# A change to a kernel

A Trainium2 kernel in raw Bass. Each change is traced through the code before it is run; then its result is given, and at the end why.

## The inputs

From the reference program:

~~~python
D_MODEL = 1024
BATCH = 1
SEQ = 128
DEPTH = 2
DEC_BATCH = 1
DEC_SEQ = 2048
PAST_LEN = 256
GRID_W = 64
N_MIXERS = 2
N_ATTN_LAYERS = (DEPTH + 1) // 2
N_MLSTM_LAYERS = DEPTH // 2
HEAD_DIM = 64
N_HEADS = D_MODEL // HEAD_DIM
N_KV_HEADS = N_HEADS // 4
GROUP = N_HEADS // N_KV_HEADS
WINDOW = 128
QBLK = 128
KWIN = QBLK + 2 * WINDOW
ROPE_BASE = 10000.0
ATTN_Q_DIM = N_HEADS * HEAD_DIM
ATTN_KV_DIM = N_KV_HEADS * HEAD_DIM
ATTN_IN_DIM = 2 * ATTN_Q_DIM + 2 * ATTN_KV_DIM
M_HEADS = 8
M_HD = D_MODEL // M_HEADS
M_DIM = M_HEADS * M_HD
M_CHUNK = 64
M_IN_DIM = 5 * M_DIM + 4 * M_HEADS
EPS = 1e-6
kernel_name = 'hybrid_dit_swa_mlstm_step'
_drawn_inputs = setup_inputs
def setup_inputs(seed: int = 0) -> dict:
    key = jax.random.key(seed)
    ks = jax.random.split(key, 24)
    def nrm(k, shape, s):
        return s * jax.random.normal(k, shape, dtype=jnp.float32)
    D = D_MODEL
    i_bias = nrm(ks[19], (N_MLSTM_LAYERS, 2, M_HEADS), 0.1)
    f_bias = 3.0 + nrm(ks[20], (N_MLSTM_LAYERS, 2, M_HEADS), 0.5)
    b_gates = jnp.stack([i_bias[:, 0], f_bias[:, 0], i_bias[:, 1], f_bias[:, 1]], axis=1).reshape(N_MLSTM_LAYERS, 4 * M_HEADS)
    return {
        'x_prompt': nrm(ks[0], (BATCH, SEQ, D), 1.0),
        'x_sample': nrm(ks[1], (DEC_BATCH, DEC_SEQ, D), 1.0),
        'cache_k': nrm(ks[2], (DEC_BATCH, N_ATTN_LAYERS, PAST_LEN, N_KV_HEADS, HEAD_DIM), 1.0),
        'cache_v': nrm(ks[3], (DEC_BATCH, N_ATTN_LAYERS, PAST_LEN, N_KV_HEADS, HEAD_DIM), 1.0),
        'state_C': nrm(ks[4], (DEC_BATCH, N_MLSTM_LAYERS, 2, M_HEADS, M_HD, M_HD), 0.5),
        'state_n': nrm(ks[5], (DEC_BATCH, N_MLSTM_LAYERS, 2, M_HEADS, M_HD), 0.5),
        'state_m': nrm(ks[6], (DEC_BATCH, N_MLSTM_LAYERS, 2, M_HEADS), 0.5),
        'c': nrm(ks[7], (DEC_BATCH, D), 1.0),
        'c_ctx': nrm(ks[8], (D,), 1.0),
        'attn_norm_w': 1.0 + nrm(ks[9], (N_ATTN_LAYERS, D), 0.02),
        'attn_ada_w': nrm(ks[10], (N_ATTN_LAYERS, D, 3 * D), 0.5 * D ** -0.5),
        'attn_ada_b': nrm(ks[11], (N_ATTN_LAYERS, 3 * D), 0.02),
        'attn_w_in': nrm(ks[12], (N_ATTN_LAYERS, D, ATTN_IN_DIM), D ** -0.5),
        'attn_sink': nrm(ks[13], (N_ATTN_LAYERS, N_HEADS), 0.5),
        'attn_w_out': nrm(ks[14], (N_ATTN_LAYERS, ATTN_Q_DIM, D), ATTN_Q_DIM ** -0.5),
        'mlstm_norm_w': 1.0 + nrm(ks[15], (N_MLSTM_LAYERS, D), 0.02),
        'mlstm_ada_w': nrm(ks[16], (N_MLSTM_LAYERS, D, 3 * D), 0.5 * D ** -0.5),
        'mlstm_ada_b': nrm(ks[17], (N_MLSTM_LAYERS, 3 * D), 0.02),
        'mlstm_w_in': nrm(ks[18], (N_MLSTM_LAYERS, D, M_IN_DIM), D ** -0.5),
        'mlstm_b_gates': b_gates,
        'mlstm_w_out': nrm(ks[21], (N_MLSTM_LAYERS, M_DIM, D), M_DIM ** -0.5),
        'final_norm_w': 1.0 + nrm(ks[22], (D,), 0.02),
    }
def setup_inputs(seed=0):
    import zlib
    import numpy as np
    out = dict(_drawn_inputs(seed))
    spreads = {}
    factors = {'state_m': 11.548,
     'attn_norm_w': 2.898,
     'attn_sink': 64.0,
     'final_norm_w': 21.443,
     'cache_k': 8.0,
     'cache_v': 8.0,
     'state_C': 3.294,
     'state_n': 3.922}
    for name, (base, spread) in spreads.items():
        noise = np.random.default_rng([zlib.crc32(name.encode()), seed]).standard_normal(out[name].shape)
        drawn = base * np.exp(spread * noise) if base else spread * noise
        out[name] = __import__('jax').numpy.asarray(drawn.astype(out[name].dtype))
    for name, factor in factors.items():
        out[name] = (out[name] * factor).astype(out[name].dtype)
    return out
~~~

## The kernel

This version passes the check below. Parts that the changes do not touch are left out, as marked.

~~~python
import math
from contextlib import ExitStack
import concourse.bass as bass
from concourse import mybir
F32 = mybir.dt.float32
F32R = mybir.dt.float32r
BF16 = mybir.dt.bfloat16
ALU = mybir.AluOpType
ACT = mybir.ActivationFunctionType
AX = mybir.AxisListType
ds = bass.ds
P = 128
D = 1024
KT = D // P
SAMPLE = 2048
NS = SAMPLE // P
CTX = NS
NT = NS + 1
T = NT * P
PAST = 256
HD = 64
# ... lines 22 to 29 left out
KLAT = PAST
# ... lines 31 to 61 left out
def settle(E, eng):
    eng.sem_inc(E.s_tick, 1)
def first_stage(E, s_first_lo):
    nc = E.nc
    tiles_only, gate_take, columns, late = (Shelf(nc, E.attn_where + x) for x in (0, 18432, 22528, 32000))
    sem = lambda n: E.semaphore(n)
# ... lines 68 to 70 left out
    s_exp, s_silu, s_sel, s_vec, s_vecs = (sem(x) for x in (
        "cond_exp", "cond_silu", "row_sum_selector", "vec_turned", "vec_copied"))
    s_ck, s_ckt, s_ckc, s_cko = (sem(x) for x in ("ck_loaded", "ck_turned", "ck_copied", "ck_stored"))
    s_ada = [sem(f"ada_loaded{j}") for j in range(6)]
    s_prod, s_row, s_gsum, s_grow, s_gst, s_turned, s_mod = (sem(x) for x in (
# ... lines 76 to 79 left out
    s_sq, s_std, s_rs, s_xn, s_tp, s_ha, s_hd, s_hi, s_lo = (sem(x) for x in (
# ... lines 81 to 85 left out
    htmp = [columns(f"htmp{j}", [P, KT, P]) for j in range(2)]
    pair = [E.arena[:, 3:7, :].rearrange("p a (b m) -> p (a b) m", m=512), late("ada1", [P, KT, 512])[:, :, :]]
    unborn = [t[:, :, x * P:(x + 4) * P] for t in (E.h_full, E.h_hi_full) for x in (8, 12)]
    ada = pair + unborn + [pair[j] for j in (0, 1, 0, 1, 1, 1)]
# ... lines 90 to 92 left out
    vecs = columns("vecs", [P, 48])
    sel = columns("sel", [P, 2])
    rows = [E.arena[:, 7, j * 512:(j + 1) * 512] for j in range(2)]
# ... lines 96 to 103 left out
    xb = own + unwritten + own + [spot] + own[0:2]
    ckt = E.h_hi_full[:, :, CTX * P:T].rearrange("p (h x) t -> p h x t", x=2)
    modps, vecps = [E.bank[0][:, 480 + j * 2 * KT:480 + (j + 1) * 2 * KT] for j in range(2)], E.bank[6]
    row_bank = lambda n: E.bank[2 + n % 2] if n < 4 else E.bank[2]
    hbank = [E.bank[4:6], E.bank[6:8]]
    x_src = lambda n: E.a["x_prompt"][0] if n == CTX else E.x_tile(n)
    cond_of = lambda n: 1 if n == CTX else 0
# ... lines 111 to 116 stand in the diff
                   8: [(1, 0, 0, 2)], 9: [(1, 0, 2, 7)], 10: [(1, 0, 7, 8), (1, 1, 0, 2)], 11: [(1, 1, 2, 6)],
                   12: [(1, 1, 6, 8)], 13: [(2, None, 0, 3)], 14: [(2, None, 3, 8)]}
    def load_chunk(sp, n):
        layer, c = n // 6, n % 6
# ... lines 121 to 127 stand in the diff
        sp.wait_ge(s_tp, n - 9 if n < 14 else n - 4)
        load_tile(sp, n)
    def load_bias(sp, layer):
        b = E.a["attn_ada_b"] if layer == 0 else E.a["mlstm_ada_b"]
        for r in range(2):
            sp.dma_start(gbias[layer][r:r + 1, :], b[:, 2 * D:3 * D]).then_inc(s_bias, 16)
    def sync(sp):
# ... lines 135 to 171 left out
    def load_mask(sp):
        sp.dma_start(E.wmask[:, :], E.a["window_mask"]).then_inc(s_wmask, 16)
    def sync_last(sp):
        sp.wait_ge(s_grow, 4)
        sp.dma_start(E.gates_dram[1], grow[1]).then_inc(s_gst, 16)
        sp.wait_ge(s_gst, 32)
# ... lines 178 to 183 stand in the diff
            pool.wait_ge(s_xn, min(n + 3, NT))
# ... lines 185 to 191 stand in the diff
                pool.tensor_copy(w_hi[:, :, :], raw[:, :, :]).then_inc(s_whi, 1)
    def scalar(act):
        with nc.allow_non_contiguous_dma(reason="short vectors"):
            act.dma_start(cnd[:, 0, :], E.a["c"].rearrange("a (p k) -> p (a k)", k=KT)).then_inc(s_cond, 16)
            act.dma_start(cnd[:, 1, :], E.a["c_ctx"].rearrange("(p k) -> p k", k=KT)).then_inc(s_cond, 16)
            act.dma_start(E.ident[:, :], E.a["ident"]).then_inc(s_ident, 16)
# ... lines 198 to 202 left out
        act.activation(cnd_e[:, :, :], cnd[:, :, :], ACT.Exp, scale=-1.0).then_inc(s_exp, 1)
        def stats(n):
# ... lines 205 to 207 left out
            act.activation(std[:, n:n + 1], ss[:, n:n + 1], ACT.Sqrt, bias=E.eps[:, 0:1], scale=1.0 / D).then_inc(s_std, 1)
        load_tile(act, 0)
        def copy_rows(n):
            act.wait_ge(s_prod, n + 1)
            if is_gate(n - 2):
                act.wait_ge(s_gsum, gate_no(n - 2) + 1)
            else:
                act.wait_ge(s_turned, turn_no(n - 2) + 1)
            act.copy(rows[n % 2][:, :], row_bank(n)[:, :]).then_inc(s_row, 1)
        def cached_keys(x):
# ... lines 218 to 236 stand in the diff
                copy_rows(CHUNK_BEHIND[n + 1])
            if n in (3, 4):
                cached_keys(n - 3)
        return copy_rows
    def vector(dve):
        dve.memset(silu[:, :, :], 0.0).then_inc(s_silu, 1)
# ... lines 243 to 245 left out
        dve.tensor_scalar(cnd_e[:, :, :], cnd_e[:, :, :], 1.0, None, ALU.add).then_inc(s_silu, 1)
# ... lines 247 to 249 left out
        dve.tensor_tensor(silu[:, :, 0:2].rearrange("p k c -> p c k"), cnd[:, :, :], cnd_e[:, :, :], ALU.mult).then_inc(s_silu, 1)
        dve.wait_ge(s_ident, 16)
        dve.tensor_reduce(sel[:, :], E.ident[:, :].rearrange("p (g r) -> p r g", g=4)[:, 0:2, :], AX.X, ALU.add).then_inc(s_sel, 1)
# ... lines 253 to 255 left out
        def scaled(n):
            reciprocal(n)
            dve.wait_ge(s_rs, n + 1)
            dve.tensor_scalar(xb[n], xb[n], rs[:, n:n + 1], None, ALU.mult).then_inc(s_xn, 1)
        def copy_rows(n):
            dve.wait_ge(s_prod, n + 1)
            if n >= 2:
                if is_gate(n - 2):
                    dve.wait_ge(s_gsum, gate_no(n - 2) + 1)
                else:
                    dve.wait_ge(s_turned, turn_no(n - 2) + 1)
            dve.tensor_copy(rows[n % 2][:, :], row_bank(n)[:, :]).then_inc(s_row, 1)
        def gate_row(n):
            layer = n // 6
            dve.wait_ge(s_gsum, gate_no(n) + 1)
# ... lines 271 to 315 stand in the diff
                scaled(n + 2)
            if n == 1:
                dve.wait_ge(s_whi, 1)
                dve.tensor_tensor(w_lo[:, :, :], raw[:, :, :], w_hi[:, :, :], ALU.subtract).then_inc(s_first_lo, 2)
            if n in (5, 8):
                gate_row(4 if n == 5 else 5)
        low_part(NT - 1)
        return copy_rows, gate_row, mods
    def turn_of(pe, n):
        layer, c = n // 6, n % 6
        pe.wait_ge(s_row, n + 1)
        if is_gate(n):
# ... lines 328 to 341 stand in the diff
                pe.wait_ge(s_grow, gate_no(n - 1) + 1)
# ... lines 343 to 348 stand in the diff
        ins.then_inc(s_prod, 1)
    def tensor(pe, first_keys):
        chunk, turn = (lambda n: chunk_of(pe, n)), (lambda n: turn_of(pe, n))
        def transposes(n):
            pe.wait_ge(s_xn, n + 1)
            if n >= 2:
                pe.wait_ge(s_ha, n - 1)
                pe.wait_ge(s_hd, n - 1)
            for k in range(KT):
                last = pe.transpose(hbank[n % 2][k // 4][:, (k % 4) * P:(k % 4 + 1) * P],
                                    xb[n][:, k * P:(k + 1) * P], E.ident[:, :])
            last.then_inc(s_tp, 1)
# ... lines 361 to 367 left out
        pe.wait_ge(s_vecs, 1)
# ... lines 369 to 376 left out
        for t in range(2, NT):
# ... lines 378 to 392 left out
            for g, part, k0, k1 in KEYS_BEHIND.get(t, ()):
                first_keys(g, k0, k1, part)
            if t in CHUNK_BEHIND:
                chunk(CHUNK_BEHIND[t])
    S = Env()
    S.sync, S.sync_ropes, S.sync_last, S.load_chunk, S.load_bias, S.load_mask = sync, sync_ropes, sync_last, load_chunk, load_bias, load_mask
    S.gpsimd, S.scalar, S.vector, S.tensor, S.chunk_of, S.turn_of = gpsimd, scalar, vector, tensor, chunk_of, turn_of
    S.s_prod = s_prod
    S.s_lo, S.s_ha, S.s_hd, S.s_mod, S.s_grow, S.s_gst = s_lo, s_ha, s_hd, s_mod, s_grow, s_gst
    return S
class Projection:
    def __init__(self, E, ctx, tag, blocks_per_iter, buffers=None):
        nc = E.nc
        self.E, self.B = E, blocks_per_iter
        sb = lambda n, s, d=F32: ctx.enter_context(nc.sbuf_tensor(f"{tag}_{n}", s, d))
        sem = lambda n: E.semaphore(f"{tag}_{n}")
# ... lines 409 to 411 left out
        self.s_hi = sem("w_hi_ready")
        self.s_lo = sem("w_lo_ready")
        self.s_used = sem("w_first_half_used")
        self.s_unit = sem("unit_done")
    def sp_load(self, sp, n, pieces):
        sp.wait_ge(self.s_lo, at(n * 2))
        settle(self.E, sp)
# ... lines 419 to 421 left out
    def pool_hi(self, pool, n, loads):
        pool.wait_ge(self.s_raw, at(loads * 16))
        for half in range(2):
# ... lines 425 to 428 left out
            settle(self.E, pool)
            k = slice(4 * half, 4 * half + 4)
            pool.tensor_copy(self.hi[:, k, :], self.raw[:, k, :]).then_inc(self.s_hi, 1)
    def act_hi(self, act, n, loads):
        act.wait_ge(self.s_raw, at(loads * 16))
        for half in range(2):
# ... lines 435 to 438 left out
            k = slice(4 * half, 4 * half + 4)
            act.copy(self.hi[:, k, :], self.raw[:, k, :]).then_inc(self.s_hi, 1)
    def dve_lo(self, dve, n, halves=(0, 1)):
        for half in halves:
            dve.wait_ge(self.s_hi, at(n * 2 + half + 1))
            k = slice(4 * half, 4 * half + 4)
            dve.tensor_tensor(self.lo[:, k, :], self.raw[:, k, :], self.hi[:, k, :],
                              ALU.subtract).then_inc(self.s_lo, 1)
    def pe_unit(self, pe, n, g, bank):
        self.pe_slices(pe, n, g, bank, 0, KT)
    def pe_slices(self, pe, n, g, bank, k0, k1, tiles=None):
        E = self.E
        first, end = GROUPS[g]
        t0, t1 = tiles or (first, end)
        tok = slice(t0 * P, t1 * P)
        out = bank[:, (t0 - first) * P:(t1 - first) * P]
        for k in range(k0, k1):
            if g == 0 and k % 4 == 0:
                pe.wait_ge(self.s_lo, at(n * 2 + k // 4 + 1))
            pe.matmul(out, self.lo[:, k, :], E.h_hi[:, k, tok], start=(k == 0), stop=False)
            pe.matmul(out, self.hi[:, k, :], E.h_lo[:, k, tok], start=False, stop=False)
            ins = pe.matmul(out, self.hi[:, k, :], E.h_hi[:, k, tok], start=False, stop=(k == KT - 1))
            if g == NG - 1 and k == 3:
                ins.then_inc(self.s_used, 1)
        if k1 == KT and t1 == end:
# ... lines 464 to 467 left out
def phase_attn(E):
    nc = E.nc
    SWAP = [(p + 16) % 32 for p in range(32)]
    with ExitStack() as ctx:
        sem = lambda n: E.semaphore(n)
        sb = Shelf(nc, E.attn_where)
        split = lambda name, at0, cols: nc.alloc_sbuf_tensor_at(name, [P, cols], F32R, offset=at0)
# ... lines 475 to 499 left out
        J = Projection(E, ctx, "attn", 5, E.first_w)
# ... lines 501 to 517 left out
        E.og_tile = lambda t, j: t[:, :, (NT - 1 - j) * P:(NT - j) * P]
        early_raw = [E.og_tile(E.h_full, n)[:, 0:KT - 1, :] for n in range(2)]
        early_hi, early_lo = ([E.og_tile(t, n) for n in range(2)] for t in (E.h_hi, E.h_lo))
        s_ogl, s_ohi, s_ewhi, s_eogl, s_ewlo = (sem(x) for x in (
            "early_og_loaded", "early_og_hi", "early_w_hi", "early_og_lo", "early_w_lo"))
        E.w_order = (1, 2, 0, 3, 4, 5, 6, 7)
# ... lines 524 to 539 left out
        PAIRED = 8
# ... lines 541 to 543 left out
        def turned_half(slot, half):
            if slot < PAIRED:
                return E.bank[4 + half][:, slot * HD:(slot + 1) * HD]
            at0 = (slot - PAIRED) * P + half * HD
            return E.bank[7][:, at0:at0 + HD]
# ... lines 549 to 556 left out
        def keys_part(i):
            if i == NG:
                return slice(0, PAST)
            t0, wl, wc = lat_ctx(i)
            return slice(KLAT + t0, KLAT + t0 + wl)
        queries_part = lambda i: slice(i * 512, i * 512 + 512)
# ... lines 563 to 574 left out
        E.count_from_one = count_from_one
        S = first_stage(E, J.s_lo)
        with nc.Block() as block:
            @block.sync
            def _(sp):
# ... lines 580 to 616 left out
                for kv in range(NKV):
# ... lines 618 to 622 left out
                    if kv == 0:
                        sp.wait_ge(S.s_gst, 16)
# ... lines 625 to 675 left out
            def _(pool):
                S.gpsimd(pool)
                pool.sem_inc(J.s_hi, 2)
                def head(kv, last):
                    rope = 0
                    for m, kind in enumerate(kinds):
                        if kind == "g":
                            sub = m // 2 - 1
                            bbase = kv * (2 * NT) + sub * NT
                            def sink_less_max(b):
# ... lines 686 to 688 left out
                                pool.tensor_tensor(sarg[:, b % 2, :], negm[:, b % 2, :],
                                                   sink[:, kv * 4 + 2 * sub:kv * 4 + 2 * sub + 2], ALU.add).then_inc(s_sarg, 1)
                            def scale(r):
# ... lines 692 to 696 left out
                                pool.tensor_tensor(g, g, shuf, ALU.mult).then_inc(s_scaled, 1)
# ... lines 698 to 722 left out
                        for g in range(NG):
# ... lines 724 to 733 left out
                            pool.tensor_tensor(o, o, turned, ALU.add).then_inc(s_rope, 1)
# ... lines 735 to 738 left out
            def _(act):
# ... lines 740 to 744 left out
                for kv in range(NKV):
# ... lines 746 to 761 left out
                    if kv == 0:
                        act.wait_ge(S.s_gst, 16)
# ... lines 764 to 774 left out
                    if kv == 0:
                        act.wait_ge(S.s_prod, 12)
# ... lines 777 to 787 left out
                    for sub in range(2):
# ... lines 789 to 805 left out
                        def exponential(b, hh):
# ... lines 807 to 810 left out
                            act.activation(x, x, ACT.Exp, bias=negm[:, b % 2, hh:hh + 1], scale=-1.0,
# ... lines 812 to 816 left out
                        def gate_tanh(g):
# ... lines 818 to 821 left out
                            act.activation(gth[g % 2][:, 0:w], unit_bank(kv, 2, g)[:, 0:w], ACT.Tanh, scale=0.5).then_inc(s_gth, 1)
# ... lines 823 to 847 left out
            def _(dve):
                copy_rows, gate_row, mods = S.vector(dve)
                dve.wait_ge(s_ready, 1)
                def rope_unit(kv, rope, m, rows, dst, off, req, g):
# ... lines 852 to 858 left out
                    settle(E, dve)
                    dve.stream_shuffle(shuf_of(kv, rope)[0:rows, 0:wl], bank[0:rows, 0:wl], SWAP).then_inc(s_shuf, 1)
                    dve.wait_ge(s_cs[b], at(kv * (16 * (8 - b)) + 16 * (rope // 2 + 1)))
                    ins = dve.tensor_tensor(dst[0:rows, off + t0:off + t0 + wl], bank[0:rows, 0:wl],
                                            cs[b][0:rows, 0, 0:wl], ALU.mult)
# ... lines 864 to 867 left out
                def head(kv, last):
# ... lines 869 to 871 left out
                    dve.tensor_scalar(nsk, sink[:, kv * 4:kv * 4 + 4].rearrange("p (a b) -> p a b", a=2), -1.0, None, ALU.mult).then_inc(s_nk, 1)
                    for m, kind in enumerate(kinds):
# ... lines 874 to 876 left out
                        def softmax_max(w):
# ... lines 878 to 883 left out
                            settle(E, dve)
# ... lines 885 to 887 left out
                            dve.tensor_tensor_reduce(x, y, window(b),
                                                     scale=-(HD ** -0.5), scalar=nsk[:, sub, hh:hh + 1],
                                                     op0=ALU.add, op1=ALU.min,
# ... lines 891 to 898 left out
                        def denominators(b):
# ... lines 900 to 902 left out
                            dve.tensor_tensor(den[:, p, :], rsum[:, p, :], esink[:, p, :], ALU.add).then_inc(s_den, 1)
# ... lines 904 to 910 left out
                        def gate(b):
# ... lines 912 to 917 left out
                            if b < LONE:
                                dve.scalar_tensor_tensor(g, weighted, 0.5, g, ALU.mult, ALU.mult).then_inc(s_og, 1)
                                return
                            dve.scalar_tensor_tensor(g, spread, 0.5, g, ALU.mult, ALU.mult).then_inc(s_gr, 1)
                            dve.wait_ge(s_gr, at((kv * 2 + sub) * (NT - LONE) + b - LONE + 1))
                            dve.tensor_tensor(g, weighted, g, ALU.mult).then_inc(s_og, 1)
                        def keys_low(i):
                            c = keys_part(i)
                            dve.wait_ge(s_khi, at(kv * (NG + 1) + i + 1))
                            dve.tensor_tensor(k_lo[:, c], kT[:, c], k_hi[:, c], ALU.subtract).then_inc(s_klo, 1)
                        def queries_low(i):
                            c = queries_part(i)
                            dve.wait_ge(s_qhi, at((kv * 2 + sub) * QPARTS + i + 1))
                            dve.tensor_tensor(q_lo[:, c], qT[:, c], q_hi[:, c], ALU.subtract).then_inc(s_qlo, 1)
                        def ungated(g):
# ... lines 933 to 935 left out
                            dve.scalar_tensor_tensor(gT[:, t0 * P:t1 * P], gth[g % 2][:, 0:w], 1.0, unit_bank(kv, m, g)[:, 0:w],
                                                     ALU.add, ALU.mult).then_inc(s_release, 1)
                        for g in range(NG):
                            t0, t1 = GROUPS[g]
                            w = (t1 - t0) * P
                            tok = slice(t0 * P, t1 * P)
# ... lines 942 to 945 left out
                            if kind == "kv":
# ... lines 947 to 956 left out
                                if kv == 0 and g == 1:
                                    mods(1)
# ... lines 959 to 978 left out
                            else:
# ... lines 980 to 985 left out
                                if g == 0 and m == 2:
                                    dve.wait_ge(s_vT, at(kv * 4 + 4))
                                    dve.wait_ge(s_nk, at(kv + 1))
                                    if kv == 0:
                                        dve.wait_ge(S.s_gst, 32)
# ... lines 991 to 999 left out
                        for s in range(1, NT + 3):
# ... lines 1001 to 1013 left out
                            if s in (11, NT - 1) and last and m == 4:
                                n = s // CTX
                                dve.wait_ge(s_ohi, at(n + 1))
                                dve.tensor_tensor(early_lo[n][:, 0:KT - 1, :], early_raw[n], early_hi[n][:, 0:KT - 1, :], ALU.subtract)
                                dve.tensor_tensor(early_lo[n][:, KT - 1, :], gT[:, n * P:(n + 1) * P], early_hi[n][:, KT - 1, :], ALU.subtract).then_inc(s_eogl, 1)
                            if s in (NT, NT + 1) and last and m == 4:
                                k, c = E.w_order[0], slice((s - NT) * 512, (s - NT) * 512 + 512)
                                dve.wait_ge(s_ewhi, at(1))
                                dve.tensor_tensor(E.w_low[:, k, c], spare[:, k, c], E.w_hi[:, k, c], ALU.subtract).then_inc(s_ewlo, 1)
                        if last and m == 4:
                            for i in range(1, 3):
                                k = E.w_order[i]
                                dve.wait_ge(s_ewhi, at(i + 1))
                                dve.tensor_tensor(E.w_low[:, k, :], spare[:, k, :], E.w_hi[:, k, :], ALU.subtract).then_inc(s_ewlo, 1)
                for kv in range(NKV):
                    head(kv, kv == NKV - 1)
            @block.tensor
            def _(pe):
                def unit(kv, m, g, k0=0, k1=KT):
                    sub = m // 2 - 1
                    if k0 > 0 or (kv, m) == (0, 0):
# ... lines 1035 to 1041 stand in the diff
                            pe.wait_ge(s_vS, at(kv * 3 + 3))
                        elif g == 0:
                            pe.wait_ge(s_pTA, at(kv * (2 * LONG) + LONG))
                            pe.wait_ge(s_pTB, at(kv * (2 * NT) + NT))
                        elif g == 2 and sub == 0:
                            pe.wait_ge(s_kvo, at(kv * 2 + 2))
                        elif g == 3:
# ... lines 1049 to 1055 left out
                    J.pe_slices(pe, kv * 5 + m, g, unit_bank(kv, m, g), k0, k1)
                def values_turned(kv):
# ... lines 1058 to 1061 left out
                    settle(E, pe)
# ... lines 1063 to 1070 left out
                def attend(kv, sub, after):
# ... lines 1072 to 1074 left out
                    def scores(b):
                        if b >= 1:
                            pe.wait_ge(s_nm, at(base + 2 * b))
                        rows = [slice(HD * hh, HD * hh + HD) for hh in range(2)]
# ... lines 1079 to 1084 left out
                        k0, k1 = KLAT + max(b - 1, 0) * P, KLAT + min(b + 2, NS) * P
                        t = slice(b * P, (b + 1) * P)
# ... lines 1087 to 1090 left out
                        for n, (x, y) in enumerate(parts):
                            for hh, r in enumerate(rows):
                                ins = pe.matmul(E.bank[2 * hh + 1][:, 0:k1 - k0], x[r, t], y[r, k0:k1],
# ... lines 1094 to 1096 left out
                    def turn(b):
# ... lines 1098 to 1103 left out
                        for i, pair in enumerate(zip(low, high)):
                            if i == PAIRED:
                                pe.wait_ge(s_upper, at((kv * 2 + sub) * LONG + long_before(b + 1)))
                            for half, (hh, t) in enumerate(pair):
                                r = slice(half * HD, half * HD + HD)
# ... lines 1109 to 1174 left out
                def first_keys(g, k0=0, k1=KT, part=None):
# ... lines 1176 to 1178 left out
                    if k0 == 0:
                        pe.wait_ge(s_ready, 1)
                        pe.wait_ge(S.s_lo, t1)
                    J.pe_slices(pe, 0, g, unit_bank(0, 0, g), k0, k1, (t0, t1))
                S.tensor(pe, first_keys)
                S.turn_of(pe, 8)
                S.chunk_of(pe, 9)
                pe.wait_ge(S.s_ha, NS)
                pe.wait_ge(S.s_hd, NS)
                first_keys(3)
                S.turn_of(pe, 9)
                first_keys(4)
                S.chunk_of(pe, 10)
                unit(0, 1, 0)
                S.turn_of(pe, 10)
# ... lines 1194 to 1197 left out
                S.chunk_of(pe, 11)
                unit(0, 1, 4)
                S.turn_of(pe, 11)
# ... lines 1201 to 1224 left out
def first_output(E, L, take):
    nc = E.nc
    sem = lambda n: E.semaphore(f"{n}_out0")
# ... lines 1228 to 1246 left out
    s_sq, s_std, s_rs, s_xn, s_tp, s_ha, s_hd, s_hi, s_lo = (sem(x) for x in (
# ... lines 1248 to 1253 left out
    og_hi, og_lo, og_raw = ([E.og_tile(t, j) for j in range(3)] for t in (E.h_hi, E.h_lo, E.h_full))
    modulated = lambda n, k0, k1: E.h_full[:, k0:k1, n * P:(n + 1) * P]
    ybank = [E.PS[:, 0:2, :], E.PS[:, 2:4, :]]
    hbank = [E.bank[4:6], E.bank[6:8]]
    halves = lambda t: t[:, :].rearrange("p (a n) -> p a n", a=2)
    cond_of = lambda n: 1 if n == CTX else 0
# ... lines 1260 to 1285 left out
    def gpsimd(pool):
# ... lines 1287 to 1293 left out
        def high(n):
            pool.wait_ge(s_ha, n + 1)
            pool.wait_ge(s_hd, n + 1)
            settle(E, pool)
            pool.tensor_copy(E.h_hi[:, :, n * P:(n + 1) * P], modulated(n, 0, KT)).then_inc(s_hi, 1)
        for n in range(NT):
# ... lines 1300 to 1302 left out
            pool.tensor_tensor(xb[n % 2][:, :], xb[n % 2][:, :], xn[n % 2][:, :], ALU.add).then_inc(s_x1, 1)
# ... lines 1304 to 1313 left out
    def scalar(act):
        def modulate(n):
            act.wait_ge(s_tp, n + 1)
            for k in range(4):
                last = act.activation(modulated(n, k, k + 1), hbank[n % 2][0][:, k * P:(k + 1) * P].unsqueeze(1), ACT.Identity,
                                      bias=E.hshift[:, 1, cond_of(n), k:k + 1],
                                      scale=E.hscale[:, 1, cond_of(n), k:k + 1])
            last.then_inc(s_ha, 1)
        def biased(g):
# ... lines 1323 to 1325 left out
            act.activation(L.nat[:, t0 * P:t1 * P], E.bank[GATE_BANK[g]][0:4 * MH, 0:(t1 - t0) * P], ACT.Identity,
                           bias=gbias[:, 0:1]).then_inc(s_nat, 1)
# ... lines 1328 to 1330 left out
        for n in range(NT):
# ... lines 1332 to 1342 left out
            act.activation(std[:, j:j + 1], ss[:, j:j + 1], ACT.Sqrt, bias=E.eps[:, 0:1], scale=1.0 / D).then_inc(s_std, 1)
# ... lines 1344 to 1348 left out
    def vector(dve):
        def og_low(n):
            dve.wait_ge(s_oghi, n + 1 - EARLY_OG)
            dve.tensor_tensor(og_lo[n % 3], og_raw[n % 3], og_hi[n % 3], ALU.subtract).then_inc(s_oglo, 1)
        def modulate(n):
            dve.wait_ge(s_tp, n + 1)
            for k in range(4, KT):
                last = dve.tensor_scalar(modulated(n, k, k + 1), hbank[n % 2][1][:, (k - 4) * P:(k - 3) * P].unsqueeze(1),
                                         E.hscale[:, 1, cond_of(n), k:k + 1],
                                         E.hshift[:, 1, cond_of(n), k:k + 1], ALU.mult, ALU.add)
            last.then_inc(s_hd, 1)
        def low(n):
            dve.wait_ge(s_hi, n + 1)
            dve.tensor_tensor(E.h_lo[:, :, n * P:(n + 1) * P], modulated(n, 0, KT),
                              E.h_hi[:, :, n * P:(n + 1) * P], ALU.subtract).then_inc(s_lo, 1)
        for k in range(EARLY_W, KT):
            dve.wait_ge(s_whi, k - EARLY_W + 1)
            dve.tensor_tensor(w_lo[:, k, :], raw[:, k, :], w_hi[:, k, :], ALU.subtract).then_inc(s_wlo, 1)
        dve.wait_ge(s_gwhi, 1)
        dve.tensor_tensor(gw_lo[:, 0:GW], gw_raw, gw_hi[:, 0:GW], ALU.subtract).then_inc(s_gwlo, 1)
        dve.wait_ge(s_gwlo, 1)
        og_low(2)
        def gated(n):
# ... lines 1372 to 1374 left out
            if n >= 2:
                dve.wait_ge(s_tp, n - 1)
            dve.tensor_tensor(halves(xn[j]), ybank[j], halves(gbc), ALU.mult).then_inc(s_t, 1)
        for n in range(NT):
# ... lines 1379 to 1393 left out
            dve.tensor_scalar(xn[j][:, :], xb[j][:, :], rs[:, j:j + 1], None, ALU.mult).then_inc(s_xn, 1)
# ... lines 1395 to 1401 left out
    def tensor(pe):
# ... lines 1403 to 1425 left out
        def transposes(n):
            pe.wait_ge(s_xn, n + 1)
            if n >= 2:
                pe.wait_ge(s_ha, n - 1)
                pe.wait_ge(s_hd, n - 1)
# ... lines 1431 to 1433 left out
            last.then_inc(s_tp, 1)
# ... lines 1435 to 1440 left out
        def gate_unit(g):
# ... lines 1442 to 1449 left out
            if g == 4:
                pe.wait_ge(s_ha, NS)
                pe.wait_ge(s_hd, NS)
            pe.wait_ge(s_lo, t1)
# ... lines 1454 to 1463 left out
        pe.wait_ge(s_ha, NT)
        pe.wait_ge(s_hd, NT)
    O = Env()
    O.sync, O.gpsimd, O.scalar, O.vector, O.tensor = sync, gpsimd, scalar, vector, tensor
    O.s_y, O.s_nat, O.s_flat, O.s_chunks, O.s_consts, O.s_m0, O.s_causal, O.s_rows, O.s_st, O.s_ha, O.s_hd = (
        s_y, s_nat, s_flat, s_chunks, s_consts, s_m0, s_causal, s_rows, s_st, s_ha, s_hd)
# ... lines 1470 to 1474 left out
class GateTiles:
    def __init__(self, E, nat, shelf):
        self.E = E
        tile = lambda name, shape: shelf(f"gt_{name}", shape)
        sem = lambda n: E.semaphore(f"gt_{n}")
# ... lines 1480 to 1485 left out
        self.entry, self.last, self.nlast = (tile(n, [P, 8]) for n in ("entry", "last", "nlast"))
# ... lines 1487 to 1492 left out
        (self.s_rev, self.s_mag, self.s_exp, self.s_ln, self.s_step, self.s_U, self.s_R, self.s_rows, self.s_entry,
         self.s_cols, self.s_last, self.s_M, self.s_dd, self.s_dec, self.s_em, self.s_mout,
         self.s_cM, self.s_cem, self.s_ctx, self.s_w0, self.s_wk, self.s_EM, self.s_turned, self.s_done) = (sem(n) for n in (
# ... lines 1496 to 1506 left out
    def act_exp(self, act):
        for n, t in enumerate((self.lf, self.lfc)):
            act.wait_ge(self.s_mag, n + 1)
            act.activation(t[:, :], t[:, :], ACT.Exp, scale=-1.0).then_inc(self.s_exp, 1)
    def act_log(self, act):
        for n, t in enumerate((self.lf, self.lfc)):
            act.wait_ge(self.s_exp, n + 1)
            act.activation(t[:, :], t[:, :], ACT.Ln, bias=self.E.one[0:t.shape[0], 0:1]).then_inc(self.s_ln, 1)
    def act_context(self, act):
        act.wait_ge(self.s_cM, 1)
        act.activation(self.MWc[:, 2:4, :], self.MWc[:, 0:2, :], ACT.Exp, scale=-1.0).then_inc(self.s_ctx, 1)
# ... lines 1518 to 1521 left out
        act.activation(self.EMc[:, :], self.EMc[:, :], ACT.Exp, scale=-1.0).then_inc(self.s_wk, 1)
    def act_weights(self, act):
# ... lines 1524 to 1529 left out
        act.activation(self.EM[:, :], self.EM[:, :], ACT.Exp, scale=-1.0).then_inc(self.s_EM, 1)
# ... lines 1531 to 1535 left out
    def dve(self, dve, s_consts, s_m0, J):
        E = self.E
# ... lines 1538 to 1547 left out
        for n, (rows, G, lf, b, U, R) in enumerate(sets):
# ... lines 1549 to 1552 left out
        for rows, G, lf, b, U, R in sets:
# ... lines 1554 to 1556 left out
        for rows, G, lf, b, U, R in sets:
            dve.tensor_tensor(pair(U), part(G, 0), pair(b), ALU.subtract).then_inc(self.s_U, 1)
        for n, (rows, G, lf, b, U, R) in enumerate(sets):
            dve.wait_ge(self.s_U, n + 1)
            dve.tensor_tensor_scan(R[:, 0:P], self.zeros[0:rows, :], U[:, 0:P], -BIG, ALU.add, ALU.max).then_inc(self.s_R, 1)
            dve.tensor_tensor_scan(backward(R, rows), self.zeros[0:rows, :], backward(U, rows), -BIG, ALU.add, ALU.max).then_inc(self.s_R, 1)
# ... lines 1563 to 1566 left out
        dve.tensor_tensor(self.m_out[:, :], self.bc[:, ends], self.nlastc[:, 0:2], ALU.subtract).then_inc(self.s_mout, 1)
        dve.tensor_tensor(pair(self.EMc), pair(self.bc), pair_of(self.MWc), ALU.add).then_inc(self.s_cem, 1)
# ... lines 1569 to 1572 left out
        rows = E.bank[2][0:1, :].rearrange("p (x y c) -> p x y c", x=2, c=NS)
# ... lines 1574 to 1586 left out
        dve.tensor_tensor(heads(self.dec_row), self.O[:, :, 1:NS + 1], heads(self.last_row), ALU.subtract).then_inc(self.s_dd, 1)
# ... lines 1588 to 1594 left out
        dve.tensor_scalar(self.nlast[:, 0:2], self.last[:, 0:2], -1.0, None, ALU.mult).then_inc(self.s_last, 2)
        dve.tensor_tensor(pair(self.EM), pair(self.b), self.MW[:, 0:2, :], ALU.add).then_inc(self.s_em, 1)
# ... lines 1597 to 1601 left out
        dve.wait_ge(self.s_turned, 2)
# ... lines 1603 to 1606 left out
        dve.wait_ge(self.s_turned, 3)
        columns(WK_COL, 6)
        dve.tensor_copy(E.decay[:, :, :, :], E.bank[6][:, 2 * P:4 * P].rearrange("p (d h c) -> p d h c", d=2, c=NS)).then_inc(self.s_done, 1)
        dve.wait_ge(self.s_turned, 4)
        columns(EM_COL, 4)
    def pe_rows(self, pe):
        E = self.E
        pe.wait_ge(self.s_rev, 1)
        pe.wait_ge(self.s_R, 2)
        for x, t in enumerate((self.R, self.b)):
            for d, order in ((0, E.ident[:, :]), (1, self.rev[:, :])):
                at0 = x * 2 * P + d * P
# ... lines 1619 to 1624 left out
    def pe_entry(self, pe):
        E = self.E
# ... lines 1627 to 1631 left out
        ins.then_inc(self.s_turned, 1)
        self.turn(pe, 4, self.U).then_inc(self.s_turned, 1)
# ... lines 1634 to 1638 left out
    def pe_columns(self, pe):
        E = self.E
# ... lines 1641 to 1643 left out
        pe.matmul(E.bank[6][:, 2 * P:4 * P], self.ones[0:1, :], self.dec_row[:, :, :, :].rearrange("p d h c -> p (d h c)"),
                  start=True, stop=True).then_inc(self.s_turned, 1)
        pe.wait_ge(self.s_EM, 1)
        pe.wait_ge(self.s_done, 2)
        self.turn(pe, 4, self.EM).then_inc(self.s_turned, 1)
def pair_of(t):
    return t[:, 0:2, :]
class FinalOutput:
    def __init__(self, E):
        self.E = E
        sem = lambda n: E.semaphore(f"{n}_out1")
# ... lines 1655 to 1680 left out
    def load_og(self, sp, n, k0, k1):
        with self.E.nc.allow_non_contiguous_dma(reason="512-byte rows"):
            sp.dma_start(self.og_raw[n % 3][:, k0:k1, :], self.E.ogT_dram[k0:k1, :, n * P:(n + 1) * P].rearrange("k p t -> p k t")).then_inc(self.s_og[n % 3], 16)
# ... lines 1684 to 1691 left out
        E = self.E
# ... lines 1693 to 1709 left out
    def pool(self, pool):
        for n in range(1, 3):
            self.og_high(pool, n)
        for n in range(NT - 1):
# ... lines 1714 to 1716 left out
            pool.tensor_tensor(self.xb[n % 3], self.xb[n % 3], self.scaled[n % 2], ALU.add).then_inc(self.s_x1, 1)
# ... lines 1718 to 1734 left out
    def dve_first_og(self, dve, gT):
# ... lines 1736 to 1738 left out
        dve.tensor_tensor(lo[:, KT - 1, :], gT[:, 0:P], hi[:, KT - 1, :], ALU.subtract).then_inc(self.s_oglo, 1)
    def act(self, act):
        E = self.E
        for i in range(self.EARLY_W, 2 * KT):
            self.w_high(act, i)
        for n in range(NT):
# ... lines 1745 to 1752 left out
            act.activation(self.std[:, j:j + 1], self.ss[:, j:j + 1], ACT.Sqrt, bias=E.eps[:, 0:1], scale=1.0 / D).then_inc(self.s_std, 1)
            act.wait_ge(self.s_xn, n + 1)
            act.dma_start(E.out_prompt if n == CTX else E.out_sample[n * P:(n + 1) * P, :], self.y[j]).then_inc(self.s_st[j], 16)
    def dve(self, dve):
        E = self.E
        halves = lambda t: t.rearrange("p (a n) -> p a n", a=2)
        def og_low(n):
            dve.wait_ge(self.s_oghi, n)
            dve.tensor_tensor(self.og_lo[n % 3], self.og_raw[n % 3], self.og_hi[n % 3],
                              ALU.subtract).then_inc(self.s_oglo, 1)
# ... lines 1763 to 1790 left out
        E = self.E
# ... lines 1792 to 1821 left out
def phase_mlstm(E):
# ... lines 1823 to 1825 left out
    with ExitStack() as ctx:
        fixed = Shelf(nc, E.where)
        sb = lambda n, s, d=F32: fixed(f"m_{n}", s, d)
        sem = lambda n: E.semaphore(f"m_{n}")
        E.causal = sb("causal", [P, 2, P])
        E.cols = sb("gate_columns", [P, MH, NT, 3, 2])
        E.decay = sb("decay_factors", [P, 2, MH, NS])
# ... lines 1833 to 1851 left out
        J = Projection(E, ctx, "mlstm", 5, weights)
# ... lines 1853 to 1885 left out
        E.count_from_one = count_from_one
# ... lines 1887 to 1891 left out
        with nc.Block() as block:
# ... lines 1893 to 2015 left out
            def _(act):
# ... lines 2017 to 2043 left out
                def head(h, last):
# ... lines 2045 to 2090 left out
                    for s in range(STEPS):
# ... lines 2092 to 2108 left out
                        if 0 <= c < NT:
                            act.wait_ge(s_rec, at(h * NT + c + 1))
                            act.wait_ge(s_hT, at(h * NT + max(c - 2, 0)))
                            act.activation(hm[c % 3][:, :], num_bank(c)[:, 0:MHD], ACT.Copy,
                                           scale=rec[c % 2][:, 0:1]).then_inc(s_part, 1)
# ... lines 2114 to 2121 left out
            def _(dve):
# ... lines 2123 to 2128 left out
                def head(h, last):
# ... lines 2130 to 2132 left out
                    def weighted_scores(s):
# ... lines 2134 to 2136 left out
                        S = E.bank[s % 2][:, 0:P].unsqueeze(1).to_broadcast([P, 2, P])
# ... lines 2138 to 2337 left out
def build(nc, a, outs):
    E = Env()
    E.nc, E.a = nc, a
    (E.out_prompt, E.out_sample, new_k, new_v, E.new_C, E.new_n, E.new_m) = outs
    E.out_prompt = E.out_prompt[0]
    E.out_sample = E.out_sample[0]
    E.new_k = new_k[0, 0].rearrange("s h d -> s (h d)")
    E.new_v = new_v[0, 0].rearrange("s h d -> s (h d)")
    E.cache_v = a["cache_v"][0, 0].rearrange("(t p) h d -> p t (h d)", p=P)
    E.x_tile = lambda n: a["x_sample"][0, ds(n * P, P), :] if not isinstance(n, int) else a["x_sample"][0, n * P:(n + 1) * P, :]
    dram = lambda n, s: nc.dram_tensor(n, s, F32, kind="Internal").ap()
    E.gates_dram = dram("gate_rows", [2, 2, D])
    E.ckt_dram = dram("cached_keys_turned", [P, NKV * PAST])
    E.recip_dram = dram("reciprocals_by_token", [2 * NKV, 3, 2, 4 * P])
    E.ogT_dram = dram("gated_output", [KT, P, T])
    E.x1_dram = dram("layer0_output", [T, D])
    E.gate_dram = dram("gates_by_token", [4 * MH, SAMPLE])
    E.gate_ctx_dram = dram("gates_by_token_ctx", [4 * MH, P])
    E.rows_lat = dram("gate_rows_mlstm", [MH * NS, 4, P])
    E.rows_ctx = dram("gate_rows_mlstm_ctx", [MH, 4, P])
    with ExitStack() as ctx:
        sb = lambda n, s, d=F32: ctx.enter_context(nc.sbuf_tensor(n, s, d))
        E.s_tick = ctx.enter_context(nc.semaphore("tick"))
        E.s_kept = ctx.enter_context(nc.semaphore("last_attention_output_stored"))
# ... lines 2362 to 2365 left out
        E.semaphore = semaphore
        E.from_one = lambda: list(phase_semaphores)
# ... lines 2368 to 2371 left out
        E.start_at_one = start_at_one
# ... lines 2373 to 2378 left out
        E.PS = ctx.enter_context(nc.psum_tensor("psum", [P, 8, 512], F32))
        E.bank = [E.PS[:, b, :] for b in range(8)]
        E.ident = sb("ident", [P, P])
        E.eps = sb("eps", [P, 1])
        E.one = sb("one", [P, 1])
        E.hscale = sb("hscale", [P, 2, 2, KT])
        E.hshift = sb("hshift", [P, 2, 2, KT])
        with ExitStack() as c1:
            where = nc.sbuf_base
            E.h_hi = c1.enter_context(nc.sbuf_tensor("h_hi", [P, KT, T], F32R))
            E.h_hi_full = place("h_hi_full", [P, KT, T], F32, where)
            where = nc.sbuf_base
            E.h_lo = c1.enter_context(nc.sbuf_tensor("h_lo", [P, KT, T], F32R))
# ... lines 2392 to 2442 left out
~~~

## The check

Each version is built for the chip and then run in the instruction-level simulator with its race detector on. The run must end, and the outputs must be finite and agree with the reference within bounds. A version can fail by a data race, a semaphore race, a deadlock, NaN or inf, wrong values, a read of memory that it has not written, or a refusal by the build. The simulator fills memory that was never written with NaN and refuses most reads of bytes that still belong to an earlier tile. The race detector takes semaphore waits and drains, with what follows from them, as order. Queue order serves between TensorE's matmuls and transposes, except in the row-tile case below; on another engine it does not order a compute instruction's write after an earlier compute instruction's read, whatever the distance. It also counts as data races, when nothing orders them, two engines on one PSUM bank and 32-partition quadrant, reads included; two matmuls from different row tiles of one tiling mode into one bank and quadrant; and two Pool instructions in which different Q7 cores both read or both write the same 16 partitions, the cores being counted from each operand's start partition. A wait on an engine's compute instruction covers its earlier compute instructions. Most reads of SBUF or PSUM bytes last written under another tensor's name are refused, padding included.

## Change 1, to the kernel above

~~~diff
--- before.py
+++ after.py
@@ -111,6 +111,9 @@
     is_gate = lambda n: n % 6 >= 4
     gate_no = lambda n: 2 * (n // 6) + n % 6 - 4
     turn_no = lambda n: 4 * (n // 6) + n % 6
+    COLUMNS = (0, 2, 1, 3, 4, 5)
+    s_fourth, s_ha0, s_hd0, s_hi0 = (sem(x) for x in (
+        "fourth_piece_first_half", "first_tile_half_act", "first_tile_half_dve", "first_tile_half_hi"))
     AHEAD = 3
     CHUNK_BEHIND = {5: 4, 8: 5, 10: 6, 12: 7, 15: 8}
     KEYS_BEHIND = {4: [(0, 0, 0, 3)], 5: [(0, 0, 3, 5)], 6: [(0, 0, 5, 8), (0, 1, 0, 2)], 7: [(0, 1, 2, 8)],
@@ -121,7 +124,13 @@
         w = E.a["attn_ada_w"] if layer == 0 else E.a["mlstm_ada_w"]
         if used_by[n] is not None:
             sp.wait_ge(s_prod, used_by[n] + 1)
-        sp.dma_start(ada[n], w[0].rearrange("(p k) m -> p k m", k=KT)[:, :, c * 512:(c + 1) * 512]).then_inc(s_ada[n % 6], 16)
+        x = COLUMNS[c]
+        piece = w[0].rearrange("(p k) m -> p k m", k=KT)[:, :, x * 512:(x + 1) * 512]
+        if n == 3:
+            sp.dma_start(ada[n][:, 0:4, :], piece[:, 0:4, :]).then_inc(s_fourth, 16)
+            sp.dma_start(ada[n][:, 4:KT, :], piece[:, 4:KT, :]).then_inc(s_ada[n], 16)
+            return
+        sp.dma_start(ada[n], piece).then_inc(s_ada[n % 6], 16)
     def load_tile(eng, n):
         eng.dma_start(xb[n], x_src(n)).then_inc(s_x[n % NX], 16)
     def load_next(sp, n):
@@ -178,6 +187,10 @@
         sp.wait_ge(s_wmask, 16)
     def gpsimd(pool):
         E.count_from_one(pool)
+        pool.wait_ge(s_ha0, 1)
+        pool.wait_ge(s_hd0, 1)
+        settle(E, pool)
+        pool.tensor_copy(E.h_hi[:, 0:4, 0:P], htmp[0][:, 0:4, :]).then_inc(s_hi0, 1)
         for n in range(NT):
             pool.wait_ge(s_ha, n + 1)
             pool.wait_ge(s_hd, n + 1)
@@ -185,7 +198,8 @@
             if n == CTX:
                 pool.wait_ge(s_cko, 16)
             settle(E, pool)
-            pool.tensor_copy(E.h_hi[:, :, n * P:(n + 1) * P], htmp[n % 2][:, :, :]).then_inc(s_hi, 1)
+            k = slice(0 if n else 4, KT)
+            pool.tensor_copy(E.h_hi[:, k, n * P:(n + 1) * P], htmp[n % 2][:, k, :]).then_inc(s_hi, 1)
             if n == 0:
                 pool.wait_ge(s_raw, 32)
                 settle(E, pool)
@@ -218,19 +232,24 @@
             act.wait_ge(s_ckt, x + 1)
             act.copy(ckt[:, :, x, :], E.bank[3][:, :].rearrange("p (h t) -> p h t", h=NKV)).then_inc(s_ckc, 1)
         act.wait_ge(s_silu, 2)
+        def modulate(n, ks):
+            c = cond_of(n)
+            for k in ks:
+                last = act.activation(htmp[n % 2][:, k, :], hbank[n % 2][k // 4][:, (k % 4) * P:(k % 4 + 1) * P], ACT.Identity,
+                                      bias=E.hshift[:, 0, c, k:k + 1], scale=E.hscale[:, 0, c, k:k + 1])
+            return last
         stats(0)
+        act.wait_ge(s_tp, 1)
+        act.wait_ge(s_mod, 1)
+        modulate(0, (0, 1)).then_inc(s_ha0, 1)
         stats(1)
         stats(2)
-        act.wait_ge(s_mod, 1)
+        act.wait_ge(s_mod, 2)
         for n in range(NT):
             act.wait_ge(s_tp, n + 1)
             if n >= 2:
                 act.wait_ge(s_lo, n - 1)
-            c = cond_of(n)
-            for k in range(4):
-                last = act.activation(htmp[n % 2][:, k, :], hbank[n % 2][0][:, k * P:(k + 1) * P], ACT.Identity,
-                                      bias=E.hshift[:, 0, c, k:k + 1], scale=E.hscale[:, 0, c, k:k + 1])
-            last.then_inc(s_ha, 1)
+            modulate(n, range(4) if n else (4, 5)).then_inc(s_ha, 1)
             if n + AHEAD < NT:
                 stats(n + AHEAD)
             if n + 1 in CHUNK_BEHIND:
@@ -271,45 +290,51 @@
             dve.wait_ge(s_bias, 32 * (layer + 1))
             cols = slice((n % 6 - 4) * 512, (n % 6 - 3) * 512)
             dve.tensor_tensor(grow[layer][:, cols], row_bank(n)[0:2, :], gbias[layer][:, cols], ALU.add).then_inc(s_grow, 1)
-        def mods(layer):
-            dve.wait_ge(s_turned, 4 * layer + 4)
+        def mods(layer, k0=0, k1=KT):
+            dve.wait_ge(s_turned, 4 * layer + k1 // 2)
             v0 = layer * 24
             for c in range(2):
-                column = lambda b: modps[b].rearrange("p (k r) -> p k r", r=2)[:, :, c]
-                dve.tensor_tensor(E.hshift[:, layer, c, :], column(0), vecs[:, v0 + 8:v0 + 16], ALU.add)
-                ins = dve.tensor_tensor(E.hscale[:, layer, c, :], column(1), vecs[:, v0 + 16:v0 + 24], ALU.add)
+                column = lambda b: modps[b].rearrange("p (k r) -> p k r", r=2)[:, k0:k1, c]
+                dve.tensor_tensor(E.hshift[:, layer, c, k0:k1], column(0), vecs[:, v0 + 8 + k0:v0 + 8 + k1], ALU.add)
+                ins = dve.tensor_tensor(E.hscale[:, layer, c, k0:k1], column(1), vecs[:, v0 + 16 + k0:v0 + 16 + k1], ALU.add)
             ins.then_inc(s_vecs, 1)
-            dve.wait_ge(s_vecs, 2 + layer)
+            dve.wait_ge(s_vecs, 1 + layer + k1 // 4)
             for c in range(2):
-                ins = dve.scalar_tensor_tensor(E.hscale[:, layer, c, :], E.hscale[:, layer, c, :], 1.0,
-                                               vecs[:, v0:v0 + 8], ALU.add, ALU.mult)
+                ins = dve.scalar_tensor_tensor(E.hscale[:, layer, c, k0:k1], E.hscale[:, layer, c, k0:k1], 1.0,
+                                               vecs[:, v0 + k0:v0 + k1], ALU.add, ALU.mult)
             ins.then_inc(s_mod, 1)
-        def modulate(n):
+        def modulate(n, ks=range(4, KT)):
             dve.wait_ge(s_tp, n + 1)
             if n >= 2:
                 dve.wait_ge(s_lo, n - 1)
             c = cond_of(n)
-            for k in range(4, KT):
-                last = dve.tensor_scalar(htmp[n % 2][:, k, :], hbank[n % 2][1][:, (k - 4) * P:(k - 3) * P],
+            for k in ks:
+                last = dve.tensor_scalar(htmp[n % 2][:, k, :], hbank[n % 2][k // 4][:, (k % 4) * P:(k % 4 + 1) * P],
                                          E.hscale[:, 0, c, k:k + 1], E.hshift[:, 0, c, k:k + 1], ALU.mult, ALU.add)
-            last.then_inc(s_hd, 1)
+            last.then_inc(s_hd if ks[-1] == KT - 1 else s_hd0, 1)
         def low_part(n):
             dve.wait_ge(s_hi, n + 1)
-            dve.tensor_tensor(E.h_lo[:, :, n * P:(n + 1) * P], htmp[n % 2][:, :, :],
-                              E.h_hi[:, :, n * P:(n + 1) * P], ALU.subtract).then_inc(s_lo, 1)
+            k = slice(0 if n else 4, KT)
+            dve.tensor_tensor(E.h_lo[:, k, n * P:(n + 1) * P], htmp[n % 2][:, k, :],
+                              E.h_hi[:, k, n * P:(n + 1) * P], ALU.subtract).then_inc(s_lo, 1)
         dve.wait_ge(s_vec, 1)
         dve.tensor_copy(vecs[:, :], vecps[:, 0:48]).then_inc(s_vecs, 1)
         copy_rows(0)
         scaled(0)
         copy_rows(1)
+        dve.wait_ge(s_vecs, 1)
+        mods(0, 0, 4)
+        dve.wait_ge(s_mod, 1)
+        modulate(0, (2, 3))
         copy_rows(2)
+        dve.wait_ge(s_hi0, 1)
+        dve.tensor_tensor(E.h_lo[:, 0:4, 0:P], htmp[0][:, 0:4, :], E.h_hi[:, 0:4, 0:P], ALU.subtract)
         copy_rows(3)
         scaled(1)
-        dve.wait_ge(s_vecs, 1)
-        mods(0)
-        dve.wait_ge(s_mod, 1)
+        mods(0, 4, KT)
+        dve.wait_ge(s_mod, 2)
         for n in range(NT):
-            modulate(n)
+            modulate(n, range(4, KT) if n else (6, 7))
             if n >= 1:
                 low_part(n - 1)
             if n + 2 < NT:
@@ -328,14 +353,18 @@
             pe.matmul(row_bank(n)[0:2, :], sel[:, :], rows[n % 2][:, :], start=True, stop=True).then_inc(s_gsum, 1)
             return
         if layer == 1:
-            pe.wait_ge(s_mod, 1)
+            pe.wait_ge(s_mod, 2)
+        x = COLUMNS[c]
         for b in range(4):
-            at0 = ((c % 2) * 4 + b) * 2
-            ins = pe.matmul(modps[c // 2][:, at0:at0 + 2], rows[n % 2][:, b * P:(b + 1) * P], sel[:, :],
+            at0 = ((x % 2) * 4 + b) * 2
+            ins = pe.matmul(modps[x // 2][:, at0:at0 + 2], rows[n % 2][:, b * P:(b + 1) * P], sel[:, :],
                             start=True, stop=True)
         ins.then_inc(s_turned, 1)
     def chunk_of(pe, n):
-        pe.wait_ge(s_ada[n % 6], 16 * (n // 6 + 1))
+        if n == 3:
+            pe.wait_ge(s_fourth, 16)
+        else:
+            pe.wait_ge(s_ada[n % 6], 16 * (n // 6 + 1))
         if n >= 5:
             pe.wait_ge(s_row, n)
             if is_gate(n - 1):
@@ -343,6 +372,8 @@
         elif n >= 2:
             pe.wait_ge(s_row, n - 1)
         for k in range(KT):
+            if n == 3 and k == 4:
+                pe.wait_ge(s_ada[n], 16)
             q = k % 4
             ins = pe.matmul(row_bank(n)[32 * q:32 * q + 32, :], silu[:, k, :], ada[n][:, k, :],
                             start=(k < 4), stop=(k >= 4))
@@ -1035,7 +1066,7 @@
                         pass
                     elif (kv, m) == (0, 1):
                         if g == 2:
-                            pe.wait_ge(S.s_mod, 2)
+                            pe.wait_ge(S.s_mod, 3)
                         pe.wait_ge(s_release, at((1, 2, 3, NG, NG + 1)[g]))
                     elif kinds[m] == "g":
                         if g == 0 and sub == 0:
~~~

### Trace

1. The hunks in the diff's order.
 - Setup: `COLUMNS = (0, 2, 1, 3, 4, 5)`; new semaphores `s_fourth`, `s_ha0`, `s_hd0`, `s_hi0`.
 - `load_chunk`: column block `x = COLUMNS[c]`; chunk 3 arrives as two DMAs on `s_fourth` and `s_ada[3]`.
 - `gpsimd`: an extra copy of `htmp[0][:, 0:4, :]` into `E.h_hi[:, 0:4, 0:P]`; tile 0 then copies k 4..7 only.
 - `scalar`: `modulate(0, (0, 1))` before `stats(1)`; tile 0 later does `(4, 5)`; the wait becomes `s_mod` 2.
 - `vector`: `mods` takes `k0, k1`; `modulate` takes `ks`; the early `modulate(0, (2, 3))` and an early `h_lo` half are added; tile 0 later does `(6, 7)`.
 - `turn_of`, `chunk_of`: column mapping in `modps`, `s_mod` 2, the two waits for chunk 3.
 - `unit`: `S.s_mod` 3 in place of 2.

2. Column mapping. Chunk 0 is column block 0 (shift, k 0..3), chunk 1 is block 2 (scale, k 0..3), chunk 2 is block 1, chunk 3 is block 3. In `turn_of`, x = 0 writes `modps[0]` at0 0..6; x = 2 writes `modps[1]` at0 0..6; x = 1 writes `modps[0]` 8..14; x = 3 writes `modps[1]` 8..14. With `(k r)`, r = 2, k 0..3 are words 0..7 of each. So after two turns both halves that `mods(0, 0, 4)` reads exist. Gate chunks 4 and 5 keep their columns. Layer 1 uses the same map on both sides, and its `mods(1)` waits for `s_turned` 8. The values agree.

3. Chunk 3's load. `s_fourth` reaches 16 once, covering `ada[3][:, 0:4, :]`; PE waits for it, then at k == 4 for `s_ada[3]` 16. Chunk 9 waits for 32 on `s_ada[3]`: chunk 3 gives 16 and chunk 9 gives 16. Each semaphore counts one piece in flight here, so the full 16 means that piece landed. Closed.

4. Counts. `s_vecs`: the vector copy gives 1, `mods(0, 0, 4)` gives 2 and waits for 1 + 0 + 1 = 2; `mods(0, 4, KT)` gives 3 and waits for 1 + 0 + 2 = 3; `mods(1)` gives 4 and waits for 1 + 1 + 2 = 4. `s_mod`: 1, 2, 3. PE's layer-1 turns wait for 2, and unit (0, 1) at g == 2 waits for 3, the end of `mods(1)`. All match.

5. Does DVE read `modps` (bank 0) in `mods(0, 0, 4)` while PE writes the later turns into bank 0? Turn 2 waits `s_row` 3, which comes from `copy_rows(2)`, issued on DVE after these reads; a wait on that instruction covers the earlier ones. Turns 0 and 1 are complete by `s_turned` 2. No overlap. The second `mods` waits for `s_turned` 4, and turn 3 is the last layer-0 writer of `modps`.

6. Can the new waits on DVE form a cycle? `mods(0, 0, 4)` needs `s_turned` 2, hence turns 0 and 1, hence `s_row` 2, already given by `copy_rows(1)`. `modulate(0, (2, 3))` needs `s_tp` 1, that is `transposes(0)`, whose `s_xn` 1 comes from `scaled(0)` earlier on DVE. If PE placed `transposes(0)` behind turn 2, which needs `s_row` 3, there would be a cycle. PE's opening order stands in left-out lines beside `pe.wait_ge(s_vecs, 1)`; it is not guessed. `scaled(0)` sitting between `copy_rows(0)` and `copy_rows(1)` fits an early `transposes(0)`.

7. Tile 0's halves in SBUF. ACT writes `htmp[0]` k 0,1 and increments `s_ha0`; DVE writes k 2,3. For that DVE call `ks[-1]` is 3, not 7, so `last.then_inc(s_hd if ks[-1] == KT - 1 else s_hd0, 1)` raises `s_hd0`. Pool waits for both at 1, copies, raises `s_hi0`; DVE waits for it and subtracts. The later ACT (4, 5) and DVE (6, 7) raise `s_ha` and `s_hd` to 1, Pool copies k 4..7 to `s_hi` 1, and `low_part(0)` raises `s_lo` to 1. The early subtract has no increment, but `s_lo` 1 is on a later DVE instruction and covers it. Reuse of `htmp[0]` by tile 2 waits for `s_lo` 1, so it is behind every reader. SBUF is ordered.

8. PSUM reads of tile 0. `hbank = [E.bank[4:6], E.bank[6:8]]`. ACT's `modulate(0, (0, 1))` reads `hbank[0][k // 4]` with k // 4 = 0, so bank 4, columns 0:256, all 128 partitions. DVE's `modulate(0, (2, 3))` reads `hbank[0][k // 4]`, again k // 4 = 0, so bank 4, columns 256:512, all 128 partitions. Does anything order these two engines? ACT waits for `s_tp` 1 and `s_mod` 1. DVE waits for its own `s_mod` 1 and for `s_tp` 1. DVE has no wait on `s_ha0` before its reads, and ACT has no wait on `s_hd0`. The route from `s_ha0` to DVE goes through Pool's `s_hi0`, which DVE waits for only after `copy_rows(2)`, behind these reads. So both engines may read bank 4 together, in all four quadrants.

9. The Trainium skill's page "PSUM — Partial Sum Buffer" says that ScalarE and VectorE on one bank and quadrant at once collide even when both only read, disjoint columns included. The check counts exactly that pair as a data race. The column split is therefore no protection.

10. Does the passing arrangement have the same pair? There ACT took `hbank[n % 2][0]` for k 0..3 and DVE took `hbank[n % 2][1]` for k 4..7: banks 4 and 5 for even tiles, 6 and 7 for odd ones. That partition by bank still holds for n >= 1, where ACT uses `range(4)` and DVE `range(4, KT)`. A middle tile, n = 7, uses bank 6 on ACT and 7 on DVE; the last, n = 16, uses 4 and 5. Only tile 0 breaks it.

11. The second half of tile 0. ACT's `(4, 5)` and DVE's `(6, 7)` both have k // 4 = 1, so both read bank 5. ACT is behind `s_mod` 2 and `s_tp` 1; DVE is behind the same two. No wait on `s_ha` or `s_hd` separates them. A second unordered pair of the same kind.

12. Remaining places. New operands are F32 reads of PSUM by ACT and DVE and SBUF copies by Pool, with no Pool access to PSUM. Pool's new copy and its next one touch the same partitions from start 0, so each core keeps its own rows. For WAR on banks 4 and 5, `transposes(2)` waits for `s_ha` 1 and `s_hd` 1, which are behind the early reads on each engine.

13. Weighing. The arithmetic, the column permutation and the counts hold. The first fault met is ACT and DVE reading bank 4 for tile 0 with nothing between them, followed by the same in bank 5. It rests on the printed waits and is independent of timing for a detector that goes by ordering. The hang of step 6 is only possible, through unprinted lines. The forecast is a PSUM bank race.

Verdict before the run: it fails with a data race (chance of passing: 4 in 100).

### Result

The version failed with a data race.

~~~text
PsumBankConflict: PSUM bank conflict (core 0): DVE READ(psum) and the earlier Activation READ(psum) both use PSUM bank 4, partitions 0-31, and nothing orders them: the earlier instruction is Activation instruction #13 and engine DVE is only synchronized with Activation instructions through #11.
Prior Instruction I-1891 : ACT Activation out=[dt.float32@htmp0_80_set+128:[[1024, 128], [1, 128]]] in=[dt.float32@psum_set+2176:[[4096, 128], [1, 128]], dt.float32@hshift_set+1:[[32, 128], [1, 1]], dt.float32@hscale_set+1:[[32, 128], [1, 1]], 0] func=ActivationFunctionType.Identity  update:S[first_tile_half_act]++1
Current Instruction I-3995 : DVE TensorScalarPtr wait:S[transposed]>=1 out=[dt.float32@htmp0_80_set+256:[[1024, 128], [1, 128]]] in=[dt.float32@psum_set+2304:[[4096, 128], [1, 128]], dt.float32@hscale_set+2:[[32, 128], [1, 1]], dt.float32@hshift_set+2:[[32, 128], [1, 1]]] op0=AluOpType.mult reverse0=False op1=AluOpType.add reverse1=False apply_transpose=False is_tensor_scalar_addr=False is_scalar_tensor_tensor=False is_tensor_tensor_scan=False negate_second_output=False 
~~~

## Trying a fix

Steps 8 and 11 found it. `psum_set+2176` is Activation #13's k = 1, `psum_set+2304` DVE's k = 2; bank 4 starts at 2048. DVE knows Activation only through #11. DVE must wait for `s_ha0`, then `s_ha` for bank 5; moving columns between banks would change three functions.

~~~diff
--- before.py
+++ after.py
@@ -326,4 +326,5 @@
         mods(0, 0, 4)
         dve.wait_ge(s_mod, 1)
+        dve.wait_ge(s_ha0, 1)
         modulate(0, (2, 3))
         copy_rows(2)
@@ -334,4 +335,5 @@
         mods(0, 4, KT)
         dve.wait_ge(s_mod, 2)
+        dve.wait_ge(s_ha, 1)
         for n in range(NT):
             modulate(n, range(4, KT) if n else (6, 7))
~~~

Each wait puts DVE's reads behind ACT's last read of the same bank. ACT's `(0, 1)` needs only `s_mod` 1 from DVE and its `(4, 5)` only `s_mod` 2, both raised earlier. `stats(2)` already had to finish for `scaled(2)`, so it likely adds no cycle. No count changes. The remaining risk is a second fault in left-out lines, such as a tile overlapping the early `h_hi` or `h_lo` half. Chance of passing: 82 in 100.

The patched version passed the check.

The run confirms that these two waits let the simulated check pass; the patched version was not run on a chip. They cure the fault, giving up tile 0's overlap of ACT and DVE reads. Neither wait was tested alone. "needs only `s_mod` 1 from DVE" is false: ACT also waits for `s_silu` 2 and, through `scaled(0)`, `s_tp` 1. That `stats(2)` precedes `scaled(2)` rests on left-out lines. "DVE must wait" is too strong: keeping ACT's columns of tile 0 in one bank and DVE's in the other, in `transposes` and both `modulate` functions, would separate the engines too; that was not tried.

## Why change 1 failed

The check and the Trainium skill's PSUM page give the rule: ScalarE and VectorE on one bank and quadrant need an order, reads and disjoint columns included. Before the change, separate banks supplied the protection.

A chip would be exposed too. Both reads become ready on the same events, and that page measures `PSUM_COLLISION` when such reads overlap, with the colliding readers mostly getting wrong data. Whether the reads overlap in this kernel on a chip was not tested.

The trace in hindsight. The forecast was right. Steps 8 and 9 decided it, and both hold. Step 6 left PE's opening order open because those lines are left out; the patched version keeps the same DVE waits ahead of `copy_rows(2)` and ran to the end, so a hang there is ruled out in the simulator. The second pair, in step 11, was not reported, since the run stopped at the first; the code supports it, and the patched version orders it with its own wait.

To carry over. When a change re-splits PSUM accesses between two engines, reads included, compute each engine's bank from the new index; if they share a bank and quadrant, look for semaphore waits, direct or through other engines, that put one access after the other, whatever the columns.
